# A change to a kernel

A Trainium2 kernel in Tile. Each change is traced through the code before it is run; then its result is given, and at the end why.

## The inputs

From the reference program:

~~~python
D_MODEL = 1024
BATCH = 1
SEQ = 512
DEPTH = 1
CONV_WIDTH = D_MODEL
CONV_SIZE = 31
SSM_WIDTH = D_MODEL // 2
SSM_GROUP = 16
SSM_GROUPS = SSM_WIDTH // SSM_GROUP
SSM_STATE = 64
DT_MIN = 0.001
DT_MAX = 0.1
RMS_EPS = 1e-6
LN_EPS = 1e-5
IN_SPLITS = (2 * CONV_WIDTH, CONV_WIDTH, SSM_WIDTH, SSM_WIDTH, D_MODEL, D_MODEL)
IN_WIDTH = sum(IN_SPLITS)
IN_OFFSETS = [int(v) for v in np.cumsum(IN_SPLITS)[:-1]]
DEPTH_2 = 2
N_EVEN = (DEPTH_2 + 1) // 2
N_ODD = DEPTH_2 // 2
NORM_EPS = 1e-6
D_FF = 2816
CONV_WIDTH_2 = D_MODEL // 2
CONV_GROUPS = 8
CONV_TAPS = 3
RWKV_WIDTH = D_MODEL - CONV_WIDTH_2
RWKV_HEAD = 64
RWKV_HEADS = RWKV_WIDTH // RWKV_HEAD
DECAY_RANK = 32
ICLR_RANK = 32
GATE_RANK = 96
RWKV_GN_EPS = 64e-5
RWKV_SHIFT_COLS = 3 * RWKV_WIDTH + DECAY_RANK + ICLR_RANK + GATE_RANK
EVEN_IN = 3 * CONV_WIDTH_2 + RWKV_SHIFT_COLS
MLA_HEADS = 8
Q_RANK = 384
KV_RANK = 256
NOPE_DIM = 128
ROPE_DIM = 64
V_DIM = 128
QK_DIM = NOPE_DIM + ROPE_DIM
ROPE_THETA = 10000.0
def setup_inputs(seed=0):
    out = dict(first_inputs(seed))
    for name, value in second_inputs(seed + 1).items():
        if name != "x":
            out[name + "_2"] = value
    return out
def setup_inputs(seed=0):
    import zlib
    import numpy as np
    out = dict(_drawn_inputs(seed))
    spreads = {}
    factors = {'conv_ln_bias': 3.199,
     'ssm_lambda_re': 8.0,
     'ssm_b_re': 2.859,
     'ssm_b_im': 2.893,
     'ssm_c_re': 2.885,
     'ssm_c_im': 2.822,
     'b_ssm_glu': 8.0,
     'rwkv_w_up_2': 4.399,
     'rwkv_a0_2': 5.451,
     'rwkv_k_k_2': 5.859,
     'rwkv_k_a_2': 8.0,
     'rwkv_ln_w_2': 8.0,
     'rwkv_ln_b_2': 8.0,
     'mla_q_a_norm_2': 8.0,
     'mla_kv_a_norm_2': 8.0,
     'mla_q_norm_2': 8.0,
     'mla_k_norm_2': 8.0}
    for name, (base, spread) in spreads.items():
        noise = np.random.default_rng([zlib.crc32(name.encode()), seed]).standard_normal(out[name].shape)
        drawn = base * np.exp(spread * noise) if base else spread * noise
        out[name] = __import__('jax').numpy.asarray(drawn.astype(out[name].dtype))
    for name, factor in factors.items():
        out[name] = (out[name] * factor).astype(out[name].dtype)
    return out
~~~

## The kernel

This version passes the check below. Parts that the changes do not touch are left out, as marked.

~~~python
import math
from contextlib import ExitStack
import numpy as np
import concourse.bass as bass
from concourse import mybir
F32 = mybir.dt.float32
R = mybir.dt.float32r
AF = mybir.ActivationFunctionType
ALU = mybir.AluOpType
PSUM = bass.MemoryType.PSUM
T = 512
D = 1024
TWO_PI = 2.0 * math.pi
# ... lines 14 to 18 left out
VEC = {}
_o = 0
for _n, _w in (
    ("pre_g", 8), ("conv_b", 8), ("ln_g", 8), ("ln_b", 8), ("post_g", 8), ("b_glu", 4),
    ("ng", 48), ("conv_w", 248), ("mu", 14), ("w0", 4), ("a0", 4), ("k_k", 4), ("k_a", 4), ("r_k", 4),
    ("gn_w", 4), ("gn_b", 4), ("cw3", 12), ("qan", 3), ("kvan", 2), ("qn", 2), ("kn", 2), ("invf", 1),
):
    VEC[_n] = (_o, _o + _w)
    _o += _w
NVEC = _o
def tiles_kxm(w, cols):
    k = w.shape[0] // 128
    return w.reshape(k, 128, w.shape[1])[:, :, cols].transpose(1, 0, 2)
def pack(inp):
    f = {}
    a = {k: np.asarray(v) for k, v in inp.items()}
    f["xT"] = a["x"][0].T.reshape(8, 128, T).transpose(1, 0, 2)
    def pairs(w, tiles):
        k = w.shape[0] // 128
# ... lines 38 to 44 stand in the diff
    wso = pairs(a["w_ssm_out"][0], [(i,) for i in range(8)])
    f["w_cs"] = np.concatenate([wco, wso], 2)
    f["w_glu"] = pairs(a["w_ssm_glu"][0], [(0, 1, 2, 3)])
    f["w_out"] = pairs(a["w_out"][0], [(2 * i, 2 * i + 1) for i in range(4)])
    def chan(v):
        return v.reshape(-1, 128).T
    vec = np.empty((128, NVEC), np.float32)
    def put(n, v):
        s, e = VEC[n]
        vec[:, s:e] = v
    put("pre_g", chan(a["pre_norm_gain"][0]))
# ... lines 56 to 59 left out
    put("b_glu", chan(a["b_ssm_glu"][0]))
    put("ng", chan(a["norm_gains_2"]))
    put("conv_w", a["conv_w"][0].T.reshape(8, 128, 31).transpose(1, 0, 2).reshape(128, 248))
# ... lines 63 to 66 left out
    put("mu", mu.T)
    for n, src in (("w0", "rwkv_w0_2"), ("a0", "rwkv_a0_2"), ("k_k", "rwkv_k_k_2"), ("k_a", "rwkv_k_a_2"),
                   ("r_k", "rwkv_r_k_2"), ("gn_w", "rwkv_ln_w_2"), ("gn_b", "rwkv_ln_b_2")):
        put(n, chan(a[src][0]))
# ... lines 71 to 73 left out
    for n, src in (("qn", "mla_q_norm_2"), ("kn", "mla_k_norm_2")):
        w = a[src][0]
# ... lines 76 to 78 left out
    f["vec"] = vec
# ... lines 80 to 104 left out
    f["even_out"] = np.stack([outw(slice(0, 4), slice(0, 4)), outw(slice(0, 4), slice(4, 8)),
                              outw(slice(4, 6), slice(0, 8)), outw(slice(6, 8), slice(0, 8))])
    lr, li = a["ssm_lambda_re"][0].T, a["ssm_lambda_im"][0].T
    ld = np.repeat(a["ssm_log_dt"][0][None], 128, 0)
    f["s5p"] = np.concatenate([np.concatenate([lr, lr], 0), np.concatenate([li, li], 0), ld], 1)
    br, bi = (a[n][0].transpose(1, 0, 2).reshape(64, 512) for n in ("ssm_b_re", "ssm_b_im"))
    cr, ci = (a[n][0].transpose(2, 0, 1).reshape(64, 512) for n in ("ssm_c_re", "ssm_c_im"))
    f["s5bc"] = np.concatenate([np.concatenate(p, 0) for p in ((br, bi), (bi, br), (cr, ci), (ci, cr))], 1)
    f["s5d"] = a["ssm_d"][0].T
# ... lines 114 to 118 left out
    return {k: np.ascontiguousarray(v) for k, v in f.items()}
class Prog:
    def __init__(self, ctx, tc, ap):
        self.tc, self.nc, self.ap = tc, tc.nc, ap
        nc = self.nc
# ... lines 124 to 133 stand in the diff
        nc.vector.memset(self.ones, 1.0)
        self.ident = self.const.tile([128, 128], F32, name="ident")
        nc.gpsimd.affine_select(out=self.ident, in_=self.ones, pattern=[[1, 128]], base=0,
                                channel_multiplier=-1, compare_op=ALU.is_equal, fill=0.0)
        self.eps6 = self.const.tile([128, 1], F32, name="eps6")
# ... lines 139 to 141 left out
        self.x = [self.res.tile([128, T], F32, name=f"x{k}") for k in range(8)]
        self.xh = [self.res.tile([128, T], R, name=f"xh{k}") for k in range(8)]
        self.xl = [self.res.tile([128, T], R, name=f"xl{k}") for k in range(8)]
        self.rs = None
        self.ph = None
    def v(self, name, i):
        s = VEC[name][0] + i
        return self.vec[:, s:s + 1]
    def t(self, name, tag="t", shape=(128, T), dt=F32):
# ... lines 151 to 156 stand in the diff
        for o in range(0, n, 1024):
            m = min(1024, n - o)
            raw = self.wr.tile([128, 1024], F32, name="raw", tag="raw")
            h = self.whp.tile([128, 1024], R, name="wh", tag="wh")
            l = self.wlp.tile([128, 1024], R, name="wl", tag="wl")
            nc.sync.dma_start(raw[:, :m], src[:, o:o + m])
            nc.scalar.copy(h[:, :m], raw[:, :m])
            nc.vector.tensor_tensor(out=l[:, :m], in0=raw[:, :m], in1=h[:, :m].bitcast(F32), op=ALU.subtract)
            hs.append(h)
            ls.append(l)
        return hs, ls
    def mm3(self, ps, h, l, off, xh, xl, start=True, stop=True):
        n = len(xh)
        for k in range(n):
            i, o = divmod(off + 128 * k, 1024)
            s = slice(o, o + 128)
            a, b = start and k == 0, stop and k == n - 1
            self.nc.tensor.matmul(ps, h[i][:, s], xh[k], start=a, stop=False)
            self.nc.tensor.matmul(ps, h[i][:, s], xl[k], start=False, stop=False)
            self.nc.tensor.matmul(ps, l[i][:, s], xh[k], start=False, stop=b)
    def split(self, src, hi, lo):
        self.nc.scalar.copy(hi, src)
        self.nc.vector.tensor_tensor(out=lo, in0=src, in1=hi.bitcast(F32), op=ALU.subtract)
    def sumsq(self, src, acc, out=None):
        nc = self.nc
        if acc is None:
            acc = self.t("acc", "acc")
            nc.scalar.activation(acc, src, AF.Square)
        else:
            sq = self.t("sq", "sq")
            nc.scalar.activation(sq, src, AF.Square)
            nc.gpsimd.tensor_tensor(out=acc, in0=acc, in1=sq, op=ALU.add)
        return acc
    def prep(self, k, g, acc):
        nc = self.nc
        nc.scalar.activation(self.xh[k], self.x[k], AF.Copy, scale=g)
        nc.vector.scalar_tensor_tensor(out=self.xl[k], in0=self.x[k], scalar=g, in1=self.xh[k].bitcast(F32),
                                       op0=ALU.mult, op1=ALU.subtract)
# ... lines 195 to 201 stand in the diff
        r = (self.t("rsl", local if local == "rs" else "t") if local else self.res.tile([128, T], F32, name="rs", tag="rs"))
        nc.vector.reciprocal(r, s)
        return r
def gcol(P, L, j, k):
    return P.v("ng", (L * 3 + j) * 8 + k)
def ffn(P, L, j, nxt, out=None):
    nc, tc = P.nc, P.tc
    gu, dn = P.ap["ffn_gu"][L * 2 + j], P.ap["ffn_dn"][L * 2 + j]
    rs = P.rs
    with tc.tile_pool(name=f"f{L}{j}", bufs=2) as ph, tc.tile_pool(name=f"m{L}{j}", bufs=1) as mp:
        P.ph = ph
        mh = [mp.tile([128, T], R, name=f"mh{i}") for i in range(11)]
        ml = [mp.tile([128, T], R, name=f"ml{i}") for i in range(11)]
        acc = None
        for hh in range(2):
            for f in range(11):
                h, l = P.wload(gu[hh * 11 + f], 2048)
                pg = P.ps()
                P.mm3(pg, h, l, 0, P.xh, P.xl)
                pu = P.ps()
                P.mm3(pu, h, l, 1024, P.xh, P.xl)
                gp = P.t("gp", "gp")
                nc.vector.tensor_tensor(out=gp, in0=pg, in1=rs, op=ALU.mult)
                sg = P.t("sg", "sg")
                nc.scalar.activation(sg, gp, AF.Silu)
                up = P.t("up", "up")
                nc.vector.tensor_tensor(out=up, in0=pu, in1=rs, op=ALU.mult)
# ... lines 229 to 231 left out
            for o in range(8):
                h, l = P.wload(dn[hh, o], 1408)
                ps = P.ps()
                P.mm3(ps, h, l, 0, mh, ml)
                nc.vector.scalar_tensor_tensor(out=P.x[o], in0=ps, scalar=0.5, in1=P.x[o],
                                               op0=ALU.mult, op1=ALU.add)
                if hh == 1:
                    if nxt is not None:
                        acc = P.prep(o, gcol(P, *nxt, o), acc)
                    else:
                        nc.sync.dma_start(out[:, o, :], P.x[o])
        if nxt is not None:
            P.rs = P.rstd_of(acc)
def s5_tables(P, mp):
    nc = P.nc
    V = nc.vector
    GP = nc.gpsimd
    sm = P.s5
    n_ = [0]
    def small(m=1):
        n_[0] += 1
        return sm.tile([128, m, 32] if m > 1 else [128, 32], F32, name=f"s5t{n_[0]}")
    def tmp(m=1):
        return sm.tile([128, m, 32] if m > 1 else [128, 32], F32, name="s5x", tag=f"s5x{m}", bufs=12 if m == 1 else 4)
    def tt(out, a, b, op, e=V):
# ... lines 257 to 264 stand in the diff
    V.memset(sgn[0:64], 1.0)
    V.memset(sgn[64:128], -1.0)
    nsgn = sm.tile([128, 1], F32, name="nsgn")
    V.memset(nsgn[0:64], -1.0)
    V.memset(nsgn[64:128], 1.0)
    halfpi = sm.tile([128, 1], F32, name="halfpi")
    V.memset(halfpi, math.pi / 2)
    lr, li, ld = prm[:, 0:32], prm[:, 32:64], prm[:, 64:96]
    dt, lrdt, mag, th = small(), small(), small(), small()
    nc.scalar.activation(dt, ld, AF.Exp)
    tt(lrdt, lr, dt, ALU.mult)
    nc.scalar.activation(mag, lrdt, AF.Exp)
    tt(th, li, dt, ALU.mult)
    n1, r = small(), small()
    V.tensor_scalar(out=n1, in0=th, scalar1=1.0 / TWO_PI, scalar2=MAGIC, op0=ALU.mult, op1=ALU.add)
    V.tensor_scalar(out=n1, in0=n1, scalar1=MAGIC, scalar2=None, op0=ALU.subtract)
    V.scalar_tensor_tensor(out=r, in0=n1, scalar=-PI_C1, in1=th, op0=ALU.mult, op1=ALU.add)
    V.scalar_tensor_tensor(out=r, in0=n1, scalar=-PI_C2, in1=r, op0=ALU.mult, op1=ALU.add)
    V.scalar_tensor_tensor(out=r, in0=n1, scalar=-PI_C3, in1=r, op0=ALU.mult, op1=ALU.add)
    V.tensor_scalar(out=r, in0=r, scalar1=PI_CLAMP, scalar2=-PI_CLAMP, op0=ALU.min, op1=ALU.max)
    ab = small()
    V.scalar_tensor_tensor(out=ab, in0=r, scalar=-1.0, in1=r, op0=ALU.mult, op1=ALU.max)
# ... lines 287 to 293 stand in the diff
    tt(pi[:, 1], mag, sn, ALU.mult)
    ar, ai = pr[:, 1], pi[:, 1]
    am1, den, t1, t2, zr, zi = (small() for _ in range(6))
    V.tensor_scalar(out=am1, in0=ar, scalar1=1.0, scalar2=None, op0=ALU.subtract)
    tt(den, lr, lr, ALU.mult)
    tt(t1, li, li, ALU.mult)
    tt(den, den, t1, ALU.add)
    V.reciprocal(den, den)
    tt(t1, am1, lr, ALU.mult)
    tt(t2, ai, li, ALU.mult)
    tt(t1, t1, t2, ALU.add)
    tt(zr, t1, den, ALU.mult)
    tt(t1, ai, lr, ALU.mult)
    tt(t2, am1, li, ALU.mult)
    tt(t1, t1, t2, ALU.subtract)
    tt(zi, t1, den, ALU.mult)
    V.tensor_scalar(out=zi, in0=zi, scalar1=nsgn, scalar2=None, op0=ALU.mult)
    bb, bbs = (sm.tile([128, 32, 16], F32, name=n) for n in ("s5bb", "s5bbs"))
# ... lines 312 to 323 stand in the diff
        tt(u1, a_r, b_r, ALU.mult)
        tt(u2, a_i, b_i, ALU.mult)
        tt(o_r, u1, u2, ALU.subtract)
        u3, u4 = tmp(m), tmp(m)
        tt(u3, a_r, b_i, ALU.mult)
        tt(u4, a_i, b_r, ALU.mult)
        tt(o_i, u3, u4, ALU.add)
    cmul(pr[:, 2], pi[:, 2], ar, ai, ar, ai, 1)
    p2 = [pr[:, 2], pi[:, 2]]
    cmul(pr[:, 3], pi[:, 3], ar, ai, *p2, 1)
    cmul(pr[:, 4], pi[:, 4], *p2, *p2, 1)
# ... lines 335 to 341 stand in the diff
    mg8 = small()
    tt(mg8, mag, mag, ALU.mult)
    tt(mg8, mg8, mg8, ALU.mult)
    tt(mg8, mg8, mg8, ALU.mult)
    ssn = small()
    V.tensor_scalar(out=ssn, in0=sn, scalar1=sgn, scalar2=None, op0=ALU.mult)
    rot = []
    c, s = cs, ssn
    for i in range(8):
        w, u1, u2 = tmp(), tmp(), tmp()
        c2, s2 = (small(), small()) if i >= 2 else (tmp(), tmp())
        tt(u1, c, c, ALU.mult)
        tt(u2, s, s, ALU.mult)
        tt(c2, u1, u2, ALU.subtract)
        V.scalar_tensor_tensor(out=s2, in0=c, scalar=2.0, in1=s, op0=ALU.mult, op1=ALU.mult)
        tt(u1, c2, c2, ALU.mult)
        tt(u2, s2, s2, ALU.mult)
        tt(w, u1, u2, ALU.add)
        V.tensor_scalar(out=w, in0=w, scalar1=-0.5, scalar2=1.5, op0=ALU.mult, op1=ALU.add)
        tt(c2, c2, w, ALU.mult)
        tt(s2, s2, w, ALU.mult)
        c, s = c2, s2
        if i >= 2:
            rot.append((c, s))
    prr, nspr = small(8), small(8)
    for j in range(8):
        V.tensor_copy(prr[:, j], pr[:, 7 - j])
        V.tensor_copy(nspr[:, j], nspi[:, 7 - j])
    perm = sm.tile([128, 128], F32, name="perm")
    V.tensor_copy(perm[:, 0:64], P.ident[:, 64:128])
    V.tensor_copy(perm[:, 64:128], P.ident[:, 0:64])
    return dict(bc=bc, bb=bb, bbs=bbs, dd=dd, prr=prr, nspr=nspr, spr=spr, npi=npi, mg8=mg8, rot=rot, perm=perm)
def s5_quarter(P, tb, q, u_dram, y_dram):
    nc = P.nc
    V, GP = nc.vector, nc.gpsimd
# ... lines 377 to 397 stand in the diff
    GP.memset(s[:, :, 0:1], 0.0)
    ra = P.t("ra").rearrange("p (g k) -> p g k", g=8)
    for i in range(6):
        m = 1 << i
        cq, sq = (a[:, gs].unsqueeze(2).to_broadcast([128, 8, m]) for a in tb["rot"][i])
        A, B, C, S_ = ra[:, :, 0:m], ra[:, :, m:2 * m], c[:, :, m:2 * m], s[:, :, m:2 * m]
        GP.tensor_tensor(out=A, in0=c[:, :, 0:m], in1=cq, op=ALU.mult)
        GP.tensor_tensor(out=B, in0=s[:, :, 0:m], in1=sq, op=ALU.mult)
        GP.tensor_tensor(out=C, in0=A, in1=B, op=ALU.subtract)
        GP.tensor_tensor(out=A, in0=s[:, :, 0:m], in1=cq, op=ALU.mult)
        GP.tensor_tensor(out=B, in0=c[:, :, 0:m], in1=sq, op=ALU.mult)
# ... lines 409 to 433 stand in the diff
    u = P.t("us").rearrange("p (g k) -> p g k", g=8)
    ud = u_dram[128 * q:128 * q + 128, :].rearrange("(g h) (j k) -> j h g k", h=16, j=8)
    for j in range(8):
# ... lines 437 to 448 stand in the diff
    V.tensor_tensor(out=vs, in0=vs, in1=flat(c), op=ALU.mult)
# ... lines 450 to 456 stand in the diff
    st3, p23, vr3 = (a.rearrange("p (g k) -> p g k", g=8) for a in (st, p2, vr))
# ... lines 458 to 464 stand in the diff
        nc.tensor.matmul(o, w2[:, g, 1:9, :].rearrange("p j h -> p (j h)"), sh[:, g, :], start=False, stop=True)
    yq = P.t("yq").rearrange("p (g k) -> p g k", g=8)
    nc.scalar.copy(flat(yq), py)
    yd = y_dram[128 * q:128 * q + 128, :].rearrange("(g h) (j k) -> j h g k", h=16, j=8)
    for j in range(8):
        nc.sync.dma_start(yd[j], yq[16 * j:16 * j + 16])
GELU_C = math.sqrt(2.0 / math.pi)
def jk(ap):
    return ap.rearrange("p (j k) -> p k j", j=8)
def kj(ap):
    return ap.rearrange("p (k j) -> p k j", j=8)
def block1(P, nxt):
    nc, tc, ap = P.nc, P.tc, P.ap
    V, GP, A = nc.vector, nc.gpsimd, nc.scalar
    TT = V.tensor_tensor
# ... lines 480 to 504 stand in the diff
            for a in range(2):
                ps = P.ps()
# ... lines 507 to 532 stand in the diff
                cu = cup.tile([128, 30 + T], F32, name="cu")
                GP.memset(cu[:, 0:30], 0.0)
                STT(out=cu[:, 30:], in0=vb, scalar=1.0, in1=ca, op0=ALU.add, op1=ALU.mult)
                y = yc[k]
                if k in CONV_POOL:
                    A.activation(y, cu[:, 0:T], AF.Identity, scale=hcw[:, 31 * k:31 * k + 1], bias=P.v("conv_b", k))
                    for j in range(1, 31):
                        w = P.t("cw", "cw")
                        A.activation(w, cu[:, j:j + T], AF.Copy, scale=hcw[:, 31 * k + j:31 * k + j + 1])
                        GP.tensor_tensor(out=y, in0=y, in1=w, op=ALU.add)
                else:
                    V.tensor_scalar(out=y, in0=cu[:, 0:T], scalar1=hcw[:, 31 * k:31 * k + 1],
                                    scalar2=P.v("conv_b", k), op0=ALU.mult, op1=ALU.add)
# ... lines 546 to 569 stand in the diff
            nc.sync.dma_start(y, y_dram[128 * q:128 * q + 128, :])
            A.activation(p, y, AF.Square)
            V.tensor_scalar(out=p, in0=p, scalar1=0.044715, scalar2=1.0, op0=ALU.mult, op1=ALU.add)
            TT(out=p, in0=p, in1=y, op=ALU.mult)
            A.activation(p, p, AF.Tanh, scale=GELU_C)
            STT(out=g, in0=p, scalar=1.0, in1=y, op0=ALU.add, op1=ALU.mult)
            gh, gl = c(f"ygh{q}", R), c(f"ygl{q}", R)
            P.split(g, gh, gl)
            yg.append(g), ygh.append(gh), ygl.append(gl)
# ... lines 579 to 585 stand in the diff
            STT(out=t, in0=t, scalar=1.0, in1=yg[e], op0=ALU.add, op1=ALU.mult)
            TT(out=t, in0=t, in1=zs[e], op=ALU.mult)
# ... lines 588 to 596 stand in the diff
        for k in range(8):
            TT(out=yc[k], in0=yc[k], in1=mean, op=ALU.subtract)
            acc = P.sumsq(yc[k], acc)
        rl = P.rstd_of(acc, D, P.eps5, local=True)
        ch, cl = [], []
        for k in range(8):
# ... lines 603 to 624 stand in the diff
            pco = P.ps()
            P.mm3(pco, h, l, 0, ch, cl)
# ... lines 627 to 633 stand in the diff
        for i in range(4):
            h, l = P.wload(ap["w_out"][i], 2048)
            for a in range(2):
                ps = P.ps()
                P.mm3(ps, h, l, 1024 * a, P.xh, P.xl)
                o = c("og")
                A.activation(o, ps, AF.Copy, scale=P.v("post_g", 2 * i + a))
                acc = P.sumsq(ps, acc)
                og.append(o)
                nc.sync.dma_start(P.x[2 * i + a], ap["xT"][:, 2 * i + a, :])
        rp = P.rstd_of(acc, local=True)
        acc = None
        for k in range(8):
            TT(out=og[k], in0=og[k], in1=rp, op=ALU.mult)
# ... lines 648 to 654 stand in the diff
    nc, tc, ap = P.nc, P.tc, P.ap
    V, GP, A = nc.vector, nc.gpsimd, nc.scalar
    TT, STT, TS = V.tensor_tensor, V.scalar_tensor_tensor, V.tensor_scalar
    MM = nc.tensor.matmul
    rs = P.rs
    with ExitStack() as ctx:
        E = ctx.enter_context
        ph0 = E(tc.tile_pool(name="ev", bufs=1))
        tp = E(tc.tile_pool(name="evt", bufs=29))
        kp = E(tc.tile_pool(name="evk", bufs=7))
        dp = E(tc.tile_pool(name="evd", bufs=2, space=bass.MemoryType.DRAM))
        pools = {"t": tp}
        class PH:
            @staticmethod
            def tile(shape, dt, name, tag):
                return pools.get(tag, ph0).tile(shape, dt, name=name, tag=tag)
        P.ph = PH
        def c(name, shape, dt=F32):
            return ph0.tile(list(shape), dt, name=name)
        def t(name, dt=F32):
            return P.t(name, dt=dt)
        def k4(name):
            return kp.tile([128, 1024], F32, name=name, tag="k4")
        half = c("half", (128, 16))
        for i, n in enumerate(("w0", "a0", "k_a")):
            TS(out=half[:, 4 * i:4 * i + 4], in0=P.vec[:, VEC[n][0]:VEC[n][1]], scalar1=0.5, scalar2=None, op0=ALU.mult)
# ... lines 681 to 697 left out
        GP.affine_select(out=selT, in_=selT, pattern=[[-2, 2], [-1, 2], [0, 64]], base=0, channel_multiplier=1,
                         compare_op=ALU.is_equal, fill=0.0)
        mask = c("mask", (128, 128))
        V.memset(mask, 1.0)
        for h in range(2):
            GP.affine_select(out=mask[64 * h:64 * h + 64, 0:64], in_=mask[64 * h:64 * h + 64, 0:64], pattern=[[1, 64]],
                             base=0, channel_multiplier=-1, compare_op=ALU.is_gt, fill=0.0)
            GP.affine_select(out=mask[64 * h:64 * h + 64, 64:128], in_=mask[64 * h:64 * h + 64, 64:128],
                             pattern=[[1, 64]], base=0, channel_multiplier=-1, compare_op=ALU.is_ge, fill=0.0)
        rst = c("rst", (128, T))
# ... lines 708 to 715 left out
        def proj(i):
            h, l = P.wload(ap["even_in"][i], 2048)
            out = []
            for a in range(2):
                ps = P.ps()
                P.mm3(ps, h, l, 1024 * a, P.xh, P.xl)
                out.append(ps)
            return out
        ptn = [0]
        def shifted(ps, mi, out):
            pt = ph0.tile([128, 1 + T], F32, name="pt", tag="pt", bufs=2)
            GP.memset(pt[:, 0:1], 0.0)
            TT(out=pt[:, 1:], in0=ps, in1=rs, op=ALU.mult)
            GP.tensor_tensor(out=out, in0=pt[:, 0:T], in1=pt[:, 1:], op=ALU.subtract)
            STT(out=out, in0=out, scalar=P.v("mu", mi), in1=pt[:, 1:], op0=ALU.mult, op1=ALU.add)
            return out
        xd = dp.tile([128, 8, T], F32, name="xd", bufs=1)
# ... lines 733 to 735 left out
        pa, pb = proj(0)
        shifted(pa, 12, la)
        A.activation(la[0:32], la[0:32], AF.Tanh)
        shifted(pb, 13, lg)
        A.activation(lg, lg, AF.Tanh, scale=0.5)
# ... lines 741 to 743 left out
        gt, bv, yo = {}, {}, {}
        def prep_half(hf):
            k_, r_, v_, kkr = {}, {}, {}, {}
            for jj, ps in enumerate(proj(1 + 3 * hf)):
                j = 2 * hf + jj
                k_[j] = shifted(ps, 4 + j, t("k"))
            pss = P.ps("kk")
            for jj in range(2):
                j = 2 * hf + jj
                kkr[j] = t("kkr")
                TS(out=kkr[j], in0=k_[j], scalar1=P.v("k_k", j), scalar2=None, op0=ALU.mult)
                sq = t("sq")
                A.activation(sq, kkr[j], AF.Square)
                MM(pss[0:32], sel[:, jj, :], sq, start=jj == 0, stop=jj == 1)
            nr = t("nr")[0:32]
            TS(out=nr, in0=pss[0:32], scalar1=1e-24, scalar2=None, op0=ALU.max)
            A.activation(nr, nr, AF.Sqrt)
            V.reciprocal(nr, nr)
            for jj, ps in enumerate(proj(2 + 3 * hf)):
                j = 2 * hf + jj
                r_[j] = shifted(ps, j, t("r"))
            for jj, ps in enumerate(proj(3 + 3 * hf)):
                j = 2 * hf + jj
                v_[j] = shifted(ps, 8 + j, t("v"))
            ar, bk, pc = {}, {}, {}
            for jj in range(2):
                j = 2 * hf + jj
                js = slice(128 * j, 128 * j + 128)
# ... lines 772 to 774 left out
                A.activation(ld, ps, AF.Tanh, scale=0.5, bias=hw0(j))
                TS(out=ld, in0=ld, scalar1=1.0, scalar2=DECAY_C, op0=ALU.add, op1=ALU.mult)
                V.tensor_tensor_scan(out=L, data0=rst, data1=ld, initial=0.0, op0=ALU.mult, op1=ALU.add)
                GP.tensor_tensor(out=ld, in0=L, in1=ld, op=ALU.subtract)
# ... lines 779 to 781 left out
                A.activation(e3, L, AF.Exp, scale=-1.0)
# ... lines 783 to 787 left out
                A.activation(ta, ps, AF.Tanh, scale=0.5, bias=ha0(j))
# ... lines 789 to 842 left out
            for tt_ in range(1, 32):
                nq = tt_ // 2 + 1
                tmp = ph0.tile([128, 512], F32, name="tmp", tag="tmp", bufs=1)
# ... lines 846 to 852 left out
            for jj in range(2):
# ... lines 854 to 858 left out
                x1 = t("x1")[64:96]
# ... lines 860 to 876 left out
            for jj in range(2):
                j = 2 * hf + jj
                b3 = bk[j].rearrange("p (c a) -> p c a", c=8)
                GP.tensor_tensor(out=b3, in0=b3, in1=pc[j].unsqueeze(2).to_broadcast([128, 8, 128]), op=ALU.mult)
                for g in range(2):
# ... lines 882 to 889 left out
                    u_ = t("uv")
# ... lines 891 to 893 left out
        def chain_half(hf, d):
            for jj in range(2):
                yo[2 * hf + jj] = P.x[4 + jj]
            for cc in range(8):
                g, c4 = cc // 4, cc % 4
                cs = slice(128 * c4, 128 * c4 + 128)
                for jj in range(2):
# ... lines 901 to 907 left out
                    u_, b_, w = d["uv"][j, g], d["bkh"][j, g], d["wt"][j]
# ... lines 909 to 933 left out
        def post_half(hf):
            pv = P.ps("var")
            for jj in range(2):
# ... lines 937 to 940 left out
                sq = t("sq")
# ... lines 942 to 957 left out
        def outp(i, ks, os, done):
            h, l = P.wload(ap["even_out"][i], 2048)
            acc = None
            for n, o in enumerate(os):
# ... lines 962 to 964 left out
                if done:
                    acc = P.prep(o, gcol(P, *nxt, o), acc)
# ... lines 967 to 1002 left out
        acc = outp(3, range(6, 8), range(8), True)
        P.rs = P.rstd_of(acc)
# ... lines 1005 to 1007 left out
def odd(P, nxt):
    nc, tc, ap = P.nc, P.tc, P.ap
    V, GP, A = nc.vector, nc.gpsimd, nc.scalar
    TT, STT, TS = V.tensor_tensor, V.scalar_tensor_tensor, V.tensor_scalar
    MM = nc.tensor.matmul
    rs = P.rs
    with ExitStack() as ctx:
        E = ctx.enter_context
        ph0 = E(tc.tile_pool(name="od", bufs=1))
        tp = E(tc.tile_pool(name="odt", bufs=42))
        ptp = E(tc.tile_pool(name="odp", bufs=1))
        dp = E(tc.tile_pool(name="odd", bufs=1, space=bass.MemoryType.DRAM))
        pools = {"t": tp}
        class PH:
            @staticmethod
            def tile(shape, dt, name, tag):
                return pools.get(tag, ph0).tile(shape, dt, name=name, tag=tag)
        P.ph = PH
        def c(name, shape, dt=F32):
            return ph0.tile(list(shape), dt, name=name)
        def t(name, dt=F32):
            return P.t(name, dt=dt)
# ... lines 1030 to 1035 left out
        ang, n1 = t("ang"), t("n1")
# ... lines 1037 to 1046 left out
        A.activation(ct, n1, AF.Sin, scale=-1.0, bias=hp_)
# ... lines 1048 to 1060 left out
        GP.affine_select(out=neg, in_=neg, pattern=[[-1, 128]], base=0, channel_multiplier=1,
                         compare_op=ALU.is_ge, fill=-1e30)
# ... lines 1063 to 1070 left out
        GP.affine_select(out=sTr, in_=sTr, pattern=[[-2, 4], [-1, 2], [0, 64]], base=0, channel_multiplier=1,
                         compare_op=ALU.is_equal, fill=0.0)
# ... lines 1073 to 1078 left out
        zr = t("zr")
# ... lines 1080 to 1082 left out
        def proj(i):
            h, l = P.wload(ap["odd_in"][i], 2048)
            out = []
            for a in range(2):
                ps = P.ps()
                P.mm3(ps, h, l, 1024 * a, P.xh, P.xl)
                out.append(ps)
            return out
        def normed(pss, g, n):
            cs, acc = [], None
            for ps in pss:
                w = t("cw")
                TT(out=w, in0=ps, in1=rs, op=ALU.mult)
                acc = P.sumsq(w, acc)
# ... lines 1097 to 1115 left out
        TT(out=kg, in0=pe, in1=rs, op=ALU.mult)
# ... lines 1117 to 1123 left out
        def kall():
            pn = P.ps("kst")
            MM(pn[0:32], selp, kpsq[0:64], start=True, stop=False)
            for hf in range(2):
                h, l = P.wload(ap["k_up"][hf], 1024)
                for ii in range(4):
# ... lines 1130 to 1132 left out
                    sq = t("sq")
# ... lines 1134 to 1138 left out
        def kpair(p):
            kh, kl = [], []
            for i in range(3):
                pb = P.ps("kb")
# ... lines 1143 to 1145 left out
                src = kgs[2 * p + i] if i < 2 else t("kro")
# ... lines 1147 to 1151 left out
        def qpair(p):
# ... lines 1153 to 1155 left out
            for i in range(3):
                ps = P.ps()
                P.mm3(ps, h, l, 384 * i, cqh, cql)
                sq = t("sq")
# ... lines 1160 to 1191 left out
        def small(name):
            return ph0.tile([128, 1], F32, name=name, tag=name, bufs=4)
        ofs, oh, ol = [], [], []
        def head(h, K, Q):
# ... lines 1196 to 1199 left out
            pa, pb_ = pth[0], ptl[0]
            for b in range(4):
# ... lines 1202 to 1212 left out
                mx, nb, sm = small("mx"), small("nb"), small("sm")
# ... lines 1214 to 1228 left out
            for k in range(4):
                q0_ = min(128 * k, 256)
                qs = slice(q0_, T)
                va, vb = vh[2 * k + h // 4][:, hs], vl[2 * k + h // 4][:, hs]
# ... lines 1233 to 1248 left out
        for of in ofs:
# ... lines 1250 to 1252 left out
        acc = None
        for o in range(8):
            nc.sync.dma_start(P.x[o], xd[:, o, :])
        for o in range(8):
# ... lines 1257 to 1260 left out
            acc = P.prep(o, gcol(P, *nxt, o), acc)
        P.rs = P.rstd_of(acc)
# ... lines 1263 to 1268 left out
        P = Prog(ctx, tc, ap)
# ... lines 1270 to 1276 left out
def kernel(**inputs):
# ... lines 1278 to 1283 left out
    for name in _ORDER:
        a = packed[name]
        arrays[f"in_{name}_dram"] = a
        args.append(nc.dram_tensor(f"in_{name}_dram", a.shape, mybir.dt.from_np(a.dtype), kind="ExternalInput").ap())
    args.append(nc.dram_tensor("out_0_dram", (128, 8, T), F32, kind="ExternalOutput").ap())
# ... lines 1289 to 1293 left out
~~~

## The check

Each version is built for the chip and then run in the instruction-level simulator with its race detector on. The run must end, and the outputs must be finite and agree with the reference within bounds. A version can fail by a data race, a semaphore race, a deadlock, NaN or inf, wrong values, a read of memory that it has not written, or a refusal by the build. The simulator fills memory that was never written with NaN and refuses most reads of bytes that still belong to an earlier tile. Tile gives a tile its slot at its first write; tiles of one tag take their slots in the order in which the code first writes them, while other ready work may be reordered; a deadlock over slots is found when the kernel is built.

## Change 1, to the kernel above

~~~diff
--- before.py
+++ after.py
@@ -38,7 +38,7 @@
         w4 = w.reshape(k, 128, w.shape[1] // 128, 128).transpose(2, 1, 0, 3)
         return np.stack([np.stack([w4[i] for i in p], 1) for p in tiles]).reshape(len(tiles), 128, -1)
     win = a["w_in"][0]
-    order = [(24, 25), (26, 27)] + [(i, 8 + i) for i in range(8)] + [(28, 29), (30, 31)]
+    order = [(i, 8 + i) for i in range(8)] + [(24 + 2 * i, 25 + 2 * i) for i in range(4)]
     order += [(16 + 2 * i, 17 + 2 * i) for i in range(4)] + [(32 + i, 40 + i) for i in range(8)]
     f["w_in"] = pairs(win, order)
     wco = pairs(a["w_conv_out"][0], [(i,) for i in range(8)])
@@ -124,10 +124,11 @@
         E = ctx.enter_context
         self.const = E(tc.tile_pool(name="const", bufs=1))
         self.res = E(tc.tile_pool(name="res", bufs=1))
-        self.wr = E(tc.tile_pool(name="wr", bufs=4))
+        self.wr = E(tc.tile_pool(name="wr", bufs=3))
         self.whp = E(tc.tile_pool(name="whp", bufs=3))
         self.wlp = E(tc.tile_pool(name="wlp", bufs=3))
-        self.pp = E(tc.tile_pool(name="pp", bufs=8, space=PSUM))
+        self.pp = E(tc.tile_pool(name="pp", bufs=4, space=PSUM))
+        self.sp = E(tc.tile_pool(name="sp", bufs=4, space=PSUM))
         self.vec = self.const.tile([128, NVEC], F32, name="vec")
         nc.gpsimd.dma_start(self.vec, ap["vec"])
         self.ones = self.const.tile([128, 128], F32, name="ones")
@@ -151,6 +152,8 @@
         return self.ph.tile(list(shape), dt, name=name, tag=tag)
     def ps(self, name="mm"):
         return self.pp.tile([128, T], F32, name=name, tag="mm")
+    def side(self, name):
+        return self.sp.tile([128, T], F32, name=name, tag="sd")
     def wload(self, src, n):
         nc = self.nc
         hs, ls = [], []
@@ -195,7 +198,7 @@
         return self.sumsq(self.x[k], acc)
     def rstd_of(self, acc, n=D, eps=None, local=False):
         nc = self.nc
-        ps = self.ps("st")
+        ps = self.side("st")
         nc.tensor.matmul(ps, self.ones, acc, start=True, stop=True)
         s = self.t("s", "s")
         nc.scalar.activation(s, ps, AF.Sqrt, scale=1.0 / n, bias=self.eps6 if eps is None else eps)
@@ -257,8 +260,10 @@
         e.tensor_tensor(out=out, in0=a, in1=b, op=op)
     prm = sm.tile([128, 96], F32, name="s5prm")
     nc.gpsimd.dma_start(prm, P.ap["s5p"])
-    bc = sm.tile([128, 4, 32, 16], F32, name="s5bc")
-    nc.gpsimd.dma_start(bc, P.ap["s5bc"].rearrange("p (a g h) -> p a g h", a=4, g=32))
+    bc = [P.t("s5b") if i < 2 else sm.tile([128, T], F32, name=f"s5c{i}") for i in range(4)]
+    for i in range(4):
+        nc.gpsimd.dma_start(bc[i], P.ap["s5bc"][:, T * i:T * i + T])
+    bc = [x.rearrange("p (g h) -> p g h", g=32) for x in bc]
     dd = sm.tile([16, 32], F32, name="s5d")
     nc.gpsimd.dma_start(dd, P.ap["s5d"])
     sgn = sm.tile([128, 1], F32, name="sgn")
@@ -287,7 +292,9 @@
     sn, cs = small(), small()
     nc.scalar.activation(sn, r, AF.Sin)
     nc.scalar.activation(cs, ab, AF.Sin, scale=-1.0, bias=halfpi)
-    pr, pi = small(9), small(9)
+    def t9(name):
+        return P.t(name)[:, 0:288].rearrange("p (n g) -> p n g", n=9)
+    pr, pi = t9("pr"), t9("pi")
     V.memset(pr[:, 0], 1.0)
     V.memset(pi[:, 0], 0.0)
     tt(pr[:, 1], mag, cs, ALU.mult)
@@ -312,12 +319,12 @@
     tb = P.t("s5tb").rearrange("p (g h) -> p g h", g=32)
     def b3(ap):
         return ap.unsqueeze(2).to_broadcast([128, 32, 16])
-    tt(bb, bc[:, 0], b3(zr), ALU.mult, GP)
-    tt(tb, bc[:, 1], b3(zi), ALU.mult, GP)
+    tt(bb, bc[0], b3(zr), ALU.mult, GP)
+    tt(tb, bc[1], b3(zi), ALU.mult, GP)
     tt(bb, bb, tb, ALU.add, GP)
-    tt(bbs, bc[:, 1], b3(zr), ALU.mult, GP)
+    tt(bbs, bc[1], b3(zr), ALU.mult, GP)
     tb2 = P.t("s5tb2").rearrange("p (g h) -> p g h", g=32)
-    tt(tb2, bc[:, 0], b3(zi), ALU.mult, GP)
+    tt(tb2, bc[0], b3(zi), ALU.mult, GP)
     tt(bbs, bbs, tb2, ALU.subtract, GP)
     def cmul(o_r, o_i, a_r, a_i, b_r, b_i, m):
         u1, u2 = tmp(m), tmp(m)
@@ -335,7 +342,7 @@
     def rep(ap, m):
         return ap.unsqueeze(1).to_broadcast([128, m, 32])
     cmul(pr[:, 5:9], pi[:, 5:9], pr[:, 1:5], pi[:, 1:5], rep(pr[:, 4], 4), rep(pi[:, 4], 4), 4)
-    npi, nspi, spr = small(9), small(9), small(9)
+    npi, nspi, spr = small(9), t9("nspi"), small(9)
     V.tensor_scalar(out=npi, in0=pi, scalar1=-1.0, scalar2=None, op0=ALU.mult)
     V.tensor_scalar(out=nspi, in0=pi, scalar1=nsgn, scalar2=None, op0=ALU.mult)
     V.tensor_scalar(out=spr, in0=pr, scalar1=sgn, scalar2=None, op0=ALU.mult)
@@ -377,21 +384,21 @@
     gs = slice(8 * q, 8 * q + 8)
     def big(name, n=1024):
         return P.ph.tile([128, 1152], F32, name=name, tag="q4")[:, :n]
-    def pw(ap, n0, n1):
+    def outer(out, x0, p0, x1, p1, n0, n1):
         n = n1 - n0
-        return ap[:, n0:n1, gs].rearrange("p n g -> p g n").unsqueeze(3).to_broadcast([128, 8, n, 16])
-    def gh(ap, n):
-        return ap[:, gs, :].unsqueeze(2).to_broadcast([128, 8, n, 16])
+        for i in range(2):
+            o = out[:, 4 * i:4 * i + 4]
+            tmp = P.ph.tile([128, 576], F32, name="tmp", tag="s5o")[:, :64 * n].rearrange("p (g j h) -> p g j h", g=4, j=n)
+            g4 = slice(8 * q + 4 * i, 8 * q + 4 * i + 4)
+            for dst, x, p in ((o, x0, p0), (tmp, x1, p1)):
+                GP.tensor_tensor(
+                    out=dst, in0=x[:, g4, :].unsqueeze(2).to_broadcast([128, 4, n, 16]),
+                    in1=p[:, n0:n1, g4].rearrange("p n g -> p g n").unsqueeze(3).to_broadcast([128, 4, n, 16]), op=ALU.mult)
+            GP.tensor_tensor(out=o, in0=o, in1=tmp, op=ALU.add)
     t1 = big("t1").rearrange("p (g j h) -> p g j h", g=8, j=8)
-    tmp = big("tmp").rearrange("p (g j h) -> p g j h", g=8, j=8)
-    GP.tensor_tensor(out=t1, in0=gh(tb["bb"], 8), in1=pw(tb["prr"], 0, 8), op=ALU.mult)
-    GP.tensor_tensor(out=tmp, in0=gh(tb["bbs"], 8), in1=pw(tb["nspr"], 0, 8), op=ALU.mult)
-    GP.tensor_tensor(out=t1, in0=t1, in1=tmp, op=ALU.add)
+    outer(t1, tb["bb"], tb["prr"], tb["bbs"], tb["nspr"], 0, 8)
     w2 = big("w2", 1152).rearrange("p (g j h) -> p g j h", g=8, j=9)
-    tmp2 = big("tmp2", 1152).rearrange("p (g j h) -> p g j h", g=8, j=9)
-    GP.tensor_tensor(out=w2, in0=gh(tb["bc"][:, 2], 9), in1=pw(tb["spr"], 0, 9), op=ALU.mult)
-    GP.tensor_tensor(out=tmp2, in0=gh(tb["bc"][:, 3], 9), in1=pw(tb["npi"], 0, 9), op=ALU.mult)
-    GP.tensor_tensor(out=w2, in0=w2, in1=tmp2, op=ALU.add)
+    outer(w2, tb["bc"][2], tb["spr"], tb["bc"][3], tb["npi"], 0, 9)
     c = P.t("rc").rearrange("p (g k) -> p g k", g=8)
     s = P.t("rsn").rearrange("p (g k) -> p g k", g=8)
     GP.memset(c[:, :, 0:1], 1.0)
@@ -409,25 +416,26 @@
         GP.tensor_tensor(out=S_, in0=A, in1=B, op=ALU.add)
     m1 = big("m1").rearrange("p (g s) -> p g s", g=8)
     for hf in range(2):
-        ps = P.ps("tr")
+        ps = P.side("tr")
         for i in range(4):
             nc.tensor.transpose(ps[:, 128 * i:128 * i + 128], t1[:, 4 * hf + i].rearrange("p j h -> p (j h)"), P.ident)
         nc.scalar.copy(m1[:, 4 * hf:4 * hf + 4, :].rearrange("p g s -> p (g s)"), ps)
-    kt = P.s5.tile([16, 8, 128], F32, name="kt", tag="kt")
+    tz = big("tz").rearrange("p (g s) -> p g s", g=8)
+    GP.memset(tz, 0.0)
     for hf in range(2):
-        ps = P.ps("kp")
+        kt = P.s5.tile([16, 4, 128], F32, name="kt", tag="kt")
+        ps = P.side("kp")
         for i in range(4):
             g = 4 * hf + i
             nc.tensor.matmul(ps[0:16, 128 * i:128 * i + 128], tb["bb"][:, 8 * q + g, :],
                              w2[:, g, 0:8, :].rearrange("p j h -> p (j h)"), start=True, stop=True)
-        nc.scalar.copy(kt[:, 4 * hf:4 * hf + 4, :].rearrange("p g s -> p (g s)"), ps[0:16, :])
-    for g in range(8):
-        V.scalar_tensor_tensor(out=kt[:, g, 0:16], in0=P.ident[0:16, 0:16], scalar=tb["dd"][:, 8 * q + g:8 * q + g + 1],
-                               in1=kt[:, g, 0:16], op0=ALU.mult, op1=ALU.add)
-    tz = big("tz").rearrange("p (g s) -> p g s", g=8)
-    GP.memset(tz, 0.0)
-    for j in range(8):
-        nc.sync.dma_start(tz[16 * j:16 * j + 16, :, 16 * j:128], kt[:, :, 0:128 - 16 * j])
+        nc.scalar.copy(kt.rearrange("p g s -> p (g s)"), ps[0:16, :])
+        for i in range(4):
+            g = 8 * q + 4 * hf + i
+            V.scalar_tensor_tensor(out=kt[:, i, 0:16], in0=P.ident[0:16, 0:16], scalar=tb["dd"][:, g:g + 1],
+                                   in1=kt[:, i, 0:16], op0=ALU.mult, op1=ALU.add)
+        for j in range(8):
+            nc.sync.dma_start(tz[16 * j:16 * j + 16, 4 * hf:4 * hf + 4, 16 * j:128], kt[:, :, 0:128 - 16 * j])
     d0 = P.t("d0").rearrange("p (g k) -> p g k", g=8)
     GP.tensor_copy(d0, tb["mg8"][:, gs].unsqueeze(2).to_broadcast([128, 8, 64]))
     GP.memset(d0[:, :, 0:1], 0.0)
@@ -437,12 +445,12 @@
         nc.sync.dma_start(u[16 * j:16 * j + 16], ud[j])
     def flat(a):
         return a.rearrange("p g k -> p (g k)")
-    pv = P.ps("pv")
+    pv = P.side("pv")
     for g in range(8):
         nc.tensor.matmul(pv[:, 64 * g:64 * g + 64], m1[:, g, :], u[:, g, :], start=True, stop=True)
     vs = P.t("vs")
     nc.scalar.copy(vs, pv)
-    pw_ = P.ps("pvs")
+    pw_ = P.side("pvs")
     nc.tensor.matmul(pw_, tb["perm"], vs, start=True, stop=True)
     vr = P.t("vr")
     V.tensor_tensor(out=vr, in0=pw_, in1=flat(s), op=ALU.mult)
@@ -450,7 +458,7 @@
     V.tensor_tensor(out=vs, in0=vs, in1=vr, op=ALU.add)
     st = P.t("st5")
     V.tensor_tensor_scan(out=st, data0=flat(d0), data1=vs, initial=0.0, op0=ALU.mult, op1=ALU.add)
-    p2 = P.ps("pss")
+    p2 = P.side("pss")
     nc.tensor.matmul(p2, tb["perm"], st, start=True, stop=True)
     sh = P.t("sh").rearrange("p (g k) -> p g k", g=8)
     GP.memset(sh[:, :, 0:1], 0.0)
@@ -458,7 +466,7 @@
     V.tensor_tensor(out=vr3[:, :, 0:63], in0=p23[:, :, 0:63], in1=s[:, :, 0:63], op=ALU.mult)
     V.tensor_tensor(out=st3[:, :, 0:63], in0=st3[:, :, 0:63], in1=c[:, :, 0:63], op=ALU.mult)
     V.tensor_tensor(out=sh[:, :, 1:64], in0=st3[:, :, 0:63], in1=vr3[:, :, 0:63], op=ALU.subtract)
-    py = P.ps("py")
+    py = P.side("py")
     for g in range(8):
         o = py[:, 64 * g:64 * g + 64]
         nc.tensor.matmul(o, tz[:, g, :], u[:, g, :], start=True, stop=False)
@@ -480,25 +488,27 @@
     STT = V.scalar_tensor_tensor
     with ExitStack() as ctx:
         E = ctx.enter_context
-        ph0 = E(tc.tile_pool(name="b1", bufs=2))
-        tp = E(tc.tile_pool(name="b1t", bufs=10))
+        ph0 = E(tc.tile_pool(name="b1", bufs=1))
+        mp = E(tc.tile_pool(name="b1m", bufs=3))
+        zp = E(tc.tile_pool(name="b1z", bufs=12))
         dp = E(tc.tile_pool(name="dr", bufs=1, space=bass.MemoryType.DRAM))
         u_dram = dp.tile([512, T], F32, name="u_dram")
         y_dram = dp.tile([512, T], F32, name="y_dram")
-        pools = {"t": tp}
+        pools = {}
+        bufs = {"sq": 2, "cw": 2}
         class PH:
             @staticmethod
             def tile(shape, dt, name, tag):
-                if tag in ("s", "rs"):
-                    return ph0.tile(shape, dt, name=name, tag=tag, bufs=1)
-                return pools.get(tag, ph0).tile(shape, dt, name=name, tag=tag)
+                if tag in pools:
+                    return pools[tag].tile(shape, dt, name=name, tag=tag)
+                return ph0.tile(shape, dt, name=name, tag=tag, bufs=bufs.get(tag, 1))
         P.ph = PH
         def c(name, dt=F32):
             return pools["c"].tile([128, T], dt, name=name, tag="c")
-        hcw = ph0.tile([128, 248], F32, name="hcw", bufs=1)
-        V.tensor_scalar(out=hcw, in0=P.vec[:, VEC["conv_w"][0]:VEC["conv_w"][1]], scalar1=0.5, scalar2=None, op0=ALU.mult)
-        hbg = ph0.tile([128, 4], F32, name="hbg", bufs=1)
-        V.tensor_scalar(out=hbg, in0=P.vec[:, VEC["b_glu"][0]:VEC["b_glu"][1]], scalar1=0.5, scalar2=None, op0=ALU.mult)
+        def z_(name, dt=F32):
+            return zp.tile([128, T], dt, name=name, tag="z")
+        def m_(name):
+            return mp.tile([128, T], F32, name=name, tag="m")
         def proj(i):
             h, l = P.wload(ap["w_in"][i], 2048)
             out = []
@@ -507,26 +517,31 @@
                 P.mm3(ps, h, l, 1024 * a, P.xh, P.xl)
                 out.append(ps)
             return out
+        for k in range(8):
+            nc.scalar.dma_start(P.x[k], ap["xT"][:, k, :])
+        pre = proj_first(P, ap["w_in"][0])
         acc = None
         for k in range(8):
-            nc.sync.dma_start(P.x[k], ap["xT"][:, k, :])
-            acc = P.prep(k, P.v("pre_g", k), acc)
+            acc = P.sumsq(P.x[k], acc)
         rs = P.rstd_of(acc, local="rs")
+        hcw = ph0.tile([128, 248], F32, name="hcw")
+        V.tensor_scalar(out=hcw, in0=P.vec[:, VEC["conv_w"][0]:VEC["conv_w"][1]], scalar1=0.5, scalar2=None, op0=ALU.mult)
+        hbg = ph0.tile([128, 4], F32, name="hbg")
+        V.tensor_scalar(out=hbg, in0=P.vec[:, VEC["b_glu"][0]:VEC["b_glu"][1]], scalar1=0.5, scalar2=None, op0=ALU.mult)
         yc = P.x
-        with tc.tile_pool(name="s5", bufs=1) as s5p, tc.tile_pool(name="b1q", bufs=5) as q4, \
-                tc.tile_pool(name="b1cu", bufs=2) as cup:
+        zs, zc = [], []
+        sacc = ph0.tile([128, T], F32, name="sacc")
+        with tc.tile_pool(name="s5", bufs=1) as s5p, tc.tile_pool(name="b1q", bufs=4) as q4, \
+                tc.tile_pool(name="b1cu", bufs=3) as cup, tc.tile_pool(name="b1t", bufs=10) as tp, \
+                tc.tile_pool(name="b1o", bufs=1) as op_:
             P.s5 = s5p
             pools["q4"] = q4
+            pools["t"] = tp
+            pools["s5o"] = op_
             tb = s5_tables(P, None)
-            for i in range(2):
-                for a, ps in enumerate(proj(i)):
-                    u = P.t("u")
-                    TT(out=jk(u), in0=kj(ps), in1=kj(rs), op=ALU.mult)
-                    q = 2 * i + a
-                    nc.sync.dma_start(u_dram[128 * q:128 * q + 128, :], u)
-            for k in range(8):
-                pa, pb = proj(2 + k)
-                vb, ca = P.t("vb"), P.t("ca")
+            def pair(k):
+                pa, pb = pre if k == 0 else proj(k)
+                vb, ca = m_("vb"), m_("ca")
                 TT(out=vb, in0=pb, in1=rs, op=ALU.mult)
                 A.activation(vb, vb, AF.Tanh, scale=0.5)
                 TT(out=ca, in0=pa, in1=rs, op=ALU.mult)
@@ -546,24 +561,46 @@
                     for j in range(1, 31):
                         STT(out=y, in0=cu[:, j:j + T], scalar=hcw[:, 31 * k + j:31 * k + j + 1], in1=y,
                             op0=ALU.mult, op1=ALU.add)
-            for q in range(4):
-                s5_quarter(P, tb, q, u_dram, y_dram)
-        pools["c"] = E(tc.tile_pool(name="b1c", bufs=26))
-        zs = []
-        for i in range(2):
-            for a, ps in enumerate(proj(10 + i)):
-                z, sz = P.t("z"), c(f"zs{2 * i + a}")
-                TT(out=z, in0=ps, in1=rs, op=ALU.mult)
-                A.activation(z, z, AF.Silu)
-                V.tensor_scalar(out=jk(sz), in0=kj(z), scalar1=0.25, scalar2=None, op0=ALU.mult)
-                zs.append(sz)
-        zc = []
-        for i in range(4):
-            for a, ps in enumerate(proj(12 + i)):
-                z = c(f"zc{2 * i + a}")
-                TT(out=z, in0=ps, in1=rs, op=ALU.mult)
-                A.activation(z, z, AF.Silu)
-                zc.append(z)
+            def u_(i):
+                for a, ps in enumerate(proj(8 + i)):
+                    u = P.t("u")
+                    TT(out=jk(u), in0=kj(ps), in1=kj(rs), op=ALU.mult)
+                    q = 2 * i + a
+                    nc.sync.dma_start(u_dram[128 * q:128 * q + 128, :], u)
+            def zs_(i):
+                for a, ps in enumerate(proj(10 + i)):
+                    z, sz = m_("z"), z_("zs")
+                    TT(out=z, in0=ps, in1=rs, op=ALU.mult)
+                    A.activation(z, z, AF.Silu)
+                    V.tensor_scalar(out=jk(sz), in0=kj(z), scalar1=0.25, scalar2=None, op0=ALU.mult)
+                    zs.append(sz)
+            def zc_(i):
+                for a, ps in enumerate(proj(12 + i)):
+                    z = z_("zc")
+                    TT(out=z, in0=ps, in1=rs, op=ALU.mult)
+                    A.activation(z, z, AF.Silu)
+                    zc.append(z)
+            fill = [lambda: u_(0), lambda: u_(1), lambda: zs_(0), lambda: zs_(1)] + [lambda i=i: zc_(i) for i in range(4)]
+            for k in range(8):
+                pair(k)
+                fill[k]()
+                if 2 <= k < 6:
+                    s5_quarter(P, tb, k - 2, u_dram, y_dram)
+            for k in range(8):
+                if k == 1:
+                    GP.tensor_tensor(out=sacc, in0=yc[0], in1=yc[1], op=ALU.add)
+                elif k > 1:
+                    GP.tensor_tensor(out=sacc, in0=sacc, in1=yc[k], op=ALU.add)
+        pools["c"] = E(tc.tile_pool(name="b1c", bufs=25))
+        del pools["t"]
+        pools["t"] = E(tc.tile_pool(name="b1t2", bufs=4))
+        gt = []
+        for o in range(8):
+            for ps in proj(16 + o):
+                g = c("gate")
+                TT(out=g, in0=ps, in1=rs, op=ALU.mult)
+                A.activation(g, g, AF.Tanh, scale=0.5)
+                gt.append(g)
         yg, ygh, ygl = [], [], []
         for q in range(4):
             y, p, g = P.t("y5"), P.t("p5"), c(f"yg{q}")
@@ -579,7 +616,7 @@
         h, l = P.wload(ap["w_glu"][0], 2048)
         sh, sl = [], []
         for e in range(4):
-            ps = P.ps()
+            ps = P.side("glu")
             P.mm3(ps, h, l, 512 * e, ygh, ygl)
             t = P.t("gt")
             A.activation(t, ps, AF.Tanh, scale=0.25, bias=hbg[:, e:e + 1])
@@ -588,9 +625,8 @@
             a, b = c(f"sah{e}", R), c(f"sal{e}", R)
             P.split(t, a, b)
             sh.append(a), sl.append(b)
-        p1 = P.ps("ln1")
-        for k in range(8):
-            nc.tensor.matmul(p1, P.ones, yc[k], start=k == 0, stop=k == 7)
+        p1 = P.side("ln1")
+        nc.tensor.matmul(p1, P.ones, sacc, start=True, stop=True)
         mean = P.t("mean")
         A.activation(mean, p1, AF.Copy, scale=1.0 / D)
         acc = None
@@ -603,22 +639,12 @@
             TT(out=yc[k], in0=yc[k], in1=rl, op=ALU.mult)
             A.activation(yc[k], yc[k], AF.Silu, scale=P.v("ln_g", k), bias=P.v("ln_b", k))
             TT(out=yc[k], in0=yc[k], in1=zc[k], op=ALU.mult)
-            a, b = c(f"cah{k}", R), c(f"cal{k}", R)
+            f = z_ if k < 6 else c
+            a, b = f(f"cah{k}", R), f(f"cal{k}", R)
             P.split(yc[k], a, b)
             ch.append(a), cl.append(b)
-        def gates(o):
-            out = []
-            for ps in proj(16 + o):
-                g = P.t("gate")
-                TT(out=g, in0=ps, in1=rs, op=ALU.mult)
-                A.activation(g, g, AF.Tanh, scale=0.5)
-                out.append(g)
-            return out
-        gt = gates(0)
         for o in range(8):
-            gc_, gs_ = gt
-            if o < 7:
-                gt = gates(o + 1)
+            gc_, gs_ = gt[2 * o], gt[2 * o + 1]
             h, l = P.wload(ap["w_cs"][o], 1536)
             pss = P.ps()
             P.mm3(pss, h, l, 1024, sh, sl)
@@ -627,7 +653,6 @@
             STT(out=kj(gs_), in0=kj(gs_), scalar=1.0, in1=jk(pss), op0=ALU.add, op1=ALU.mult)
             STT(out=gc_, in0=gc_, scalar=1.0, in1=pco, op0=ALU.add, op1=ALU.mult)
             TT(out=P.x[o], in0=gc_, in1=gs_, op=ALU.add)
-        for o in range(8):
             A.activation(P.xh[o], P.x[o], AF.Copy, scale=0.5)
             STT(out=P.xl[o], in0=P.x[o], scalar=0.5, in1=P.xh[o].bitcast(F32), op0=ALU.mult, op1=ALU.subtract)
         og, acc = [], None
@@ -648,7 +673,18 @@
             TT(out=P.x[k], in0=og[k], in1=P.x[k], op=ALU.add)
             acc = P.prep(k, gcol(P, *nxt, k), acc)
         P.rs = P.rstd_of(acc)
-CONV_POOL = (0, 3, 6)
+def proj_first(P, src):
+    nc = P.nc
+    h, l = P.wload(src, 2048)
+    out = [P.ps(), P.ps()]
+    for k in range(8):
+        nc.scalar.activation(P.xh[k], P.x[k], AF.Copy, scale=P.v("pre_g", k))
+        nc.vector.scalar_tensor_tensor(out=P.xl[k], in0=P.x[k], scalar=P.v("pre_g", k), in1=P.xh[k].bitcast(F32),
+                                       op0=ALU.mult, op1=ALU.subtract)
+    for a in range(2):
+        P.mm3(out[a], h, l, 1024 * a, P.xh, P.xl)
+    return out
+CONV_POOL = (1, 4)
 EVEN_IN = ["even_in", "lora", "g_up", "even_out"]
 DECAY_C = -0.5 * math.exp(-0.5)
 def even(P, nxt):
~~~

### Trace

1. The hunks, in order.
   - `order`: conv pairs move to w_in tiles 0–7, u and zs columns to 8–11.
   - Pools: `wr` goes 4→3. `pp` is split into `pp` 4 and `sp` 4 banks, with `side` using tag "sd"; `rstd_of` uses it.
   - `s5_tables`: `bc` becomes four [128,512] tiles, two of them under tag "t". `pr`, `pi` and `nspi` become "t" tiles.
   - `s5_quarter`: `outer` works in halves with a one-slot "s5o" scratch. `kt` is made per half, and `tz` is zeroed before it.
   - `block1` pools: `b1` bufs 1, `b1m` 3, `b1z` 12, `b1t` 10 inside the with-block, then `b1c` 25 and `b1t2` 4.
   - `block1` order: `proj_first` comes first; pairs, fills and quarters interleave; `sacc` is a running sum; all 16 gates are computed early under tag "c"; `cah/cal` take "z" for k<6, else "c".
   - `CONV_POOL` becomes (1, 4).

2. Column order. The new list has tiles 0–7 = (i, 8+i), and 8–11 = (24,25), (26,27), (28,29), (30,31). `u_(0)` and `u_(1)` call `proj(8)` and `proj(9)`, so they get 24–27. `zs_` calls `proj(10+i)`, giving 28–31. `zc_` still begins at 12 and the gates at 16, and the second `order +=` line is unchanged. The indices match.

3. First norm. `prep` used to scale, subtract and return `sumsq(self.x[k], acc)`. `proj_first` does the first two with the same `pre_g` column, and a loop does `P.sumsq(P.x[k], acc)`. `pair(k)` later overwrites `P.x[k]` as `yc[k]`, but those squares are tracked readers of the tile, so Tile orders the write after them. `rs` is produced before `pair(0)` reads it. Values are preserved.

4. PSUM. 4 + 4 one-bank tiles make 8 banks, the whole of a partition's PSUM in the Trainium skill's PSUM page. In `block1` the "mm" users hold two at a time (`pre`, `proj`, `pss` with `pco`), so four suffice there. Each "sd" tile (pv, pvs, pss, py and the rest) is read out by work that depends only on earlier tiles. No cycle arises there.

5. `outer`. For i=0 and n=9, `tmp` is 64·9 = 576 columns, exactly the tile. `o` covers groups 0–3, i=1 covers 4–7, and `g4` follows. The operands are SBUF on GpSimd. The second half reuses the scratch after the add has read it. The sums equal the old t1 and w2.

6. `kt` and `tz`. `GP.memset(tz, 0.0)` is now issued before the DMA loops that fill groups 4hf to 4hf+3, and both touch the same tile, so they are ordered. `dd[:, g:g+1]` uses g = 8q+4hf+i, while `kt` uses i. The diagonal term lands on the right group. "q4" holds t1, w2, m1, tz: four slots, four tiles.

7. Tag "t" inside the with-block, 10 slots. The tables take s5b twice, pr, pi, s5tb, s5tb2, nspi: 7. Of these, pr, pi, s5tb, s5tb2 and nspi are not in the returned dict; `bc[2]` and `bc[3]`, which are in it, live in `s5`. The dict's `bc` list does contain the two "t" tiles, but the quarters index only 2 and 3. Each quarter takes rc, rsn, ra, d0, us, vs, vr, st5, sh, yq = 10, each freed by work needing no later quarter's tile. `u_dram` is complete after k=1, and quarter 0 runs at k=2. Closed.

8. SBUF space during the with-block, in bytes with 32-byte padding.
   - const: about 2720 as printed. res: 25·2048 = 51200. Weights: 9·4096 = 36864.
   - b1: 17408. b1m: 6144. b1z: 24576.
   - q4: 18432. cu: 3·2176 = 6528. b1t: 20480. b1o: 2304.
   - s5: prm 384, s5c 4096, dd 128, three columns 96, 29 small tiles 3712, npi and spr 2304, bb and bbs 4096, temporaries 1536 + 2048, prr and nspr 2048, perm 512, kt 2048 = 23008.

   The sum is 209664 against about 208 KiB. It fits by about 3100. After the block, 138912 + 51200 + 8192 = 198304, which also fits.

9. Tag "c", 25 slots. Is that enough for what must be alive together? Writers in code order:
   - `g = c("gate")` in `for o in range(8): for ps in proj(16 + o)`: 16 tiles, kept in `gt`.
   - `c(f"yg{q}")`, then `c(f"ygh{q}", R), c(f"ygl{q}", R)`: three per q.

   q=0 brings the count to 19, q=1 to 22, q=2 to 25. At q=3, `g` is the 26th tile and its first write needs a released slot.

10. Which of the 25 can be released before that?
    - A gate's last read is in the final `for o` loop: `gs_` is read with `in1=jk(pss)`, where `pss` is `P.mm3(pss, h, l, 1024, sh, sl)`, and `gc_` with `pco`, which needs `ch`. `sh` comes from the glu loop.
    - `ygh[0..2]` and `ygl[0..2]` are read by `P.mm3(ps, h, l, 512 * e, ygh, ygl)` for every e, up to e=3. `mm3` runs `n = len(xh)` = 4 terms, so it includes `ygh[3]`.
    - `yg[0]` is read by `STT(out=t, in0=t, scalar=1.0, in1=yg[e], ...)`, whose `t` is the Tanh of that `ps`.

    So every release needs `ygh[3]`, which `P.split(g, gh, gl)` makes from `g` of q=3, the tile that waits.

11. Can reordering break the cycle? The gates could run late only if their first writes came after the yg tiles. One tag is first written in code order, though, so all 16 gates take slots first. No "c" tile reaches its last read without `ygh[3]`, so no order of other work helps. The cycle is closed on every schedule: 28 tiles are needed and 25 exist.

12. Remaining places, briefly. Later, 16 gates + 8 `sah/sal` + 4 `cah/cal` (k = 6, 7) again make 28 before any gate is released, so the same shortage recurs. Tag "z" has 12 slots: after `zs` frees 4, k=4 wants 10 with 9 freed in straight code order. The products `TT(out=yc[k], in0=yc[k], in1=zc[k], ...)` of k=5 to 7 do not depend on the splits, so they may go first and free 12 for 12. "t" in `b1t2` holds y5 and p5, then gt, mean, rl, rp: four is enough. `sacc` adds `yc[0]` to `yc[7]` once each before the mean's matmul, as the eight accumulated matmuls did.

13. Weighing. Column order, norm, S5 halves, PSUM split and space come out sound on the printed lines. The slot cycle on tag "c" is certain and is met while the kernel is scheduled, before any simulated instruction, so no value or race fault can precede it. The forecast is a deadlock over slots found at the build, at the first write of `yg3`.

Verdict before the run: it deadlocks (chance of passing: 3 in 100).

### Result

The version deadlocked.

~~~text
DeadlockException: Deadlock detected!
Tile cal6_3452 (needed by I-3454, InstTensorTensor from kernel.py::182) is waiting for a slot of tag 'c' of pool 'b1c' (bufs=25); all of that tag's slots are held by cah6_3451, gate_2735, gate_2738, gate_2803, gate_2806, gate_2871, gate_2874, gate_2939, gate_2942, gate_3007, gate_3010, gate_3075, gate_3078, gate_3143, gate_3146, gate_3211, gate_3214, sah0_3298, sah1_3319, sah2_3340, sah3_3361, sal0_3299, sal1_3320, sal2_3341, sal3_3362.
Tile wh_3579 (needed by I-3582, InstTensorCopy from kernel.py::166) is waiting for a slot of tag 'wh' (without tag= or offset=, a tile's tag is its name) of pool 'whp' (bufs=3); all of that tag's slots are held by wh_3463, wh_3518, wh_3573.
Tile raw_3682 (needed by I-3685, InstDMACopy from kernel.py::165) is waiting for a slot of tag 'raw' (without tag= or offset=, a tile's tag is its name) of pool 'wr' (bufs=3); all of that tag's slots are held by raw_3578, raw_3627, raw_3633.
If the tiles on a line above must be live at the same time, raise bufs= for their tag or give some of them another tag.
  line 1325, in kernel: with _tile.TileContext(nc) as tc:
~~~

## Trying a fix

Step 12 found this shortage. The 25 holders in the first line are 16 gates, 8 `sah`/`sal` tiles and `cah6`; `cal6` waits, and `cah7`, `cal7` follow, which makes 28. The `wh` and `raw` lines are consequences of the stalled `cal6`. The count of steps 9 to 11 needs 28 too.

~~~diff
--- before.py
+++ after.py
@@ -592,5 +592,5 @@
                 elif k > 1:
                     GP.tensor_tensor(out=sacc, in0=sacc, in1=yc[k], op=ALU.add)
-        pools["c"] = E(tc.tile_pool(name="b1c", bufs=25))
+        pools["c"] = E(tc.tile_pool(name="b1c", bufs=28))
         del pools["t"]
         pools["t"] = E(tc.tile_pool(name="b1t2", bufs=4))
~~~

With 28 slots, 16 gates fit beside the 12 `yg` tiles, and later beside 8 `sah`/`sal` and 4 `cah`/`cal`; `og` follows released gates. The second-stage space becomes 138912 + 57344 + 8192 = 204448 of about 212,800 bytes, besides a few left-out constants. The message shows no wait on tag "z". What remains is a later fault in values or races that the stopped build hid, which looks unlikely. Chance of passing: 86 in 100.

The patched version passed the check.

The run confirms the repair for the check; the patched version was not run on a chip. Three more slots, 6144 bytes, let all 28 tiles stand together: a cure, with no added order and nothing of the change given up. "The count of steps 9 to 11 needs 28 too" is false: four open "sd" sums can free `ygh`/`ygl` 0 to 2 before `yg3`. No printed place needs the same mend.

## Why change 1 failed

The rule, from the message and the code: tiles of one tag that must be live together need that many slots. Here a gate's last read waits for a `pco` that sums all eight `ch`/`cl` pairs, so the last pair must fit beside the 16 gates. The eight `sah`/`sal` tiles stay as well. All eight `pss` sums read them, and each `w_cs` load also brings a `wh` tile that its stalled `pco` keeps. Three such tiles fill `whp`, as the `wh` line shows, so the later `pss` sums cannot run. Before the change, `gates(o + 1)` ran only one o ahead, on tag "t", so gates took no slot of "c".

On a chip. The build stops while the instructions are being ordered, so no program exists and nothing reaches a chip.

The trace in hindsight. The forecast was right, but by a wrong cause: the main finding was a stop at `yg3`. The message shows that the build got past it to `cal6`.

- Step 10, "every release needs `ygh[3]`": false. Apart from the split that makes `ygl[0]`, `ygh[0]` is read only by the k=0 terms of four sums. "sd" has 4 banks, so all four sums can run terms 0 to 2 first, likely freeing six slots.
- Step 11, "No "c" tile reaches its last read without `ygh[3]`", "closed on every schedule" and, of the `yg` stage, "28 tiles are needed": false for the same reason.
- Step 13, "at the first write of `yg3`": the message names `cal6`.

Step 12 had the real count, 16 + 8 + 4 = 28, as a mere recurrence. The pass of the patched version settles its doubts on "z" and "t", and that the space of step 8 suffices.

To carry over. When a change moves long-lived tiles onto one shared tag, list what is still unread at each later first write and compare it with bufs. Find each tile's release at its own last matmul term, since sums with separate PSUM banks can advance before later terms have their inputs.
